# A change to a kernel

A Trainium2 kernel in raw Bass. Each change is traced through the code before it is run; then its result is given, and at the end why.

## The inputs

From the reference program:

~~~python
D_MODEL = 1024
BATCH = 1
SEQ = 256
DEPTH = 2
N_MIXERS = 2
N_ATTN_LAYERS = (DEPTH + 1) // 2
N_SGU_LAYERS = DEPTH // 2
N_HEADS = 16
N_KV_HEADS = 4
HEAD_DIM = 64
Q_PER_KV = N_HEADS // N_KV_HEADS
WINDOW = 128
BLOCK = 128
Q_DIM = N_HEADS * HEAD_DIM
KV_DIM = N_KV_HEADS * HEAD_DIM
QKV_DIM = Q_DIM + 2 * KV_DIM
ALIBI_MAX_BIAS = 8.0
CHUNK = 128
SGU_HALF = 3 * D_MODEL
N_SGU_GROUPS = 8
SGU_GROUP_DIM = SGU_HALF // N_SGU_GROUPS
D_FF = 2816
CONV_WIDTH = 3
EPS = 1e-6
DEPTH_2 = 1
D_SSM = D_MODEL
SSM_HEAD_DIM = 64
SSM_HEADS = D_SSM // SSM_HEAD_DIM
SSM_GROUPS = 2
SSM_STATE = 128
CONV_WIDTH_2 = 5
D_XBC = D_SSM + 2 * SSM_GROUPS * SSM_STATE
ATTN_HEAD_DIM = 64
ATTN_HEADS = D_MODEL // ATTN_HEAD_DIM
ATTN_KV_HEADS = 4
D_ATTN = ATTN_HEADS * ATTN_HEAD_DIM
D_KV = ATTN_KV_HEADS * ATTN_HEAD_DIM
D_MIX = D_SSM + D_ATTN
D_FF_2 = 4 * D_MODEL
IN_SIZES = (D_SSM, D_XBC, 2 * SSM_HEADS, D_ATTN, D_KV, D_KV)
D_IN = sum(IN_SIZES)
_drawn_inputs = setup_inputs
def setup_inputs(seed=0):
    out = dict(first_inputs(seed))
    for name, value in second_inputs(seed + 1).items():
        if name != "x":
            out[name + "_2"] = value
    return out
def setup_inputs(seed=0):
    import zlib
    import numpy as np
    out = dict(_drawn_inputs(seed))
    spreads = {}
    factors = {'sgu_ln_g': 3.365,
     'sgu_ln_b': 8.0,
     'ffn_conv_b': 3.192,
     'conv_b_2': 8.0,
     'd_skip_2': 5.5,
     'ssm_norm_2': 2.898,
     'attn_sink_2': 8.0,
     'norm_mlp_post_2': 3.059}
    for name, (base, spread) in spreads.items():
        noise = np.random.default_rng([zlib.crc32(name.encode()), seed]).standard_normal(out[name].shape)
        drawn = base * np.exp(spread * noise) if base else spread * noise
        out[name] = __import__('jax').numpy.asarray(drawn.astype(out[name].dtype))
    for name, factor in factors.items():
        out[name] = (out[name] * factor).astype(out[name].dtype)
    return out
~~~

## The kernel

This version passes the check below. Parts that the changes do not touch are left out, as marked.

~~~python
import math
from collections import namedtuple
import concourse.bass as bass
import numpy as np
from concourse import mybir
F32 = mybir.dt.float32
F32R = mybir.dt.float32r
ACT = mybir.ActivationFunctionType
ALU = mybir.AluOpType
AX = mybir.AxisListType
P = 128
SEQ = 256
TT = SEQ // P
D = 1024
KT = D // P
EPS = 1e-6
HEADS, KV_HEADS, DH = 16, 4, 64
# ... lines 18 to 21 left out
FT = 2816 // P
SG = 3072
SGT = SG // P
SGC = SG // 512
GROUPS = 8
XT = 1536 // P
MT = 4096 // P
RING = 6
UNIT = 1024
N_QKV1 = 0
N_WO1 = N_QKV1 + QT + KVT + 2
N_FFN0 = N_WO1 + KT
N_SGV = N_FFN0 + 3 * FT
N_SGU = N_SGV + 4 * SGC
N_SGO = N_SGU + SGT
N_FFN1 = N_SGO + SGT
N_XBC = N_FFN1 + 3 * FT
N_QKV2 = N_XBC + XT
# ... lines 40 to 47 left out
C_XBC = C_CONV + 2 * FT * 4
C_LN = C_XBC + XT * 6
COLS = C_LN + SGT * 2
M_SINK1, M_SINK2, M_BV, M_DTB, M_ALOG, M_SKIP, M_BS, MISC = np.cumsum(
    [0, HEADS, HEADS, KV_HEADS * DH, 2 * HEADS, 2 * HEADS, HEADS, GROUPS * P]).tolist()
T_ID, T_LE, T_GT, T_GE, T_LT, T_ONE, T_D1, T_D2, TABLES = np.cumsum(
    [0, P, P, P, P, P, P, 3 * P, 4 * P]).tolist()
FAR = 1e30
def build(nc, w, x_in, cols_in, misc_in, tables_in, rows_in, ws_in, wdt_in, out):
    def sb(name, shape, dt=F32):
        return nc.alloc_sbuf_tensor(name, shape, dt)
    def sem(name):
        return nc.alloc_semaphore(name)
    def signals(prefix, names):
        return namedtuple(prefix, names)(*(sem(f"{prefix}_{name}") for name in names.split()))
    raw = sb("raw", [P, RING, UNIT])
# ... lines 64 to 66 left out
    a_hi = sb("a_hi", [P, 2 * KT, SEQ], F32R)
    a_lo = sb("a_lo", [P, 2 * KT, SEQ], F32R)
    cols = sb("cols", [P, COLS])
    misc = sb("misc", [P, MISC])
    tab = sb("tab", [P, TABLES])
    row = sb("row", [P, 2, D])
    wdt = sb("wdt", [P, KT, 32])
    wdt_hi = sb("wdt_hi", [P, KT, 32], F32R)
    wdt_lo = sb("wdt_lo", [P, KT, 32], F32R)
    st = sb("st", [P, 96])
    pad = sb("pad", [P, 2, SEQ + 4])
    arena = sb("arena", [P, 16640])
    ps = nc.alloc_psum_tensor("ps", [P, 8, 512], F32)
    def cut(at, *shape):
        n = math.prod(shape)
        assert at + n <= 16640
        v = arena[:, at:at + n]
        if len(shape) == 1:
            return v
        names = "abcd"[:len(shape)]
        return v.rearrange(f"p ({' '.join(names)}) -> p {' '.join(names)}",
                           **{k: s for k, s in zip(names[1:], shape[1:])})
    ident, le, gt, ge, lt, one = (tab[:, o:o + P] for o in (T_ID, T_LE, T_GT, T_GE, T_LT, T_ONE))
    ybuf = cut(0, TT, D)
    junk = cut(2048, D)
    raw_loaded = [sem(f"raw_loaded{s}") for s in range(RING)]
# ... lines 93 to 99 stand in the diff
        s = n % RING
        act.wait_ge(raw_loaded[s], 16 * (n // RING + 1) + 16 * i)
        if n >= RING:
            act.wait_ge(unit_used, n - RING + 1 + RING * i)
        act.activation(w_hi[:, s, :], raw[:, s, :], ACT.Copy).then_inc(hi_done, 1)
    def lo_of(dve, n, i=0):
        s = n % RING
        dve.wait_ge(hi_done, n + 1 + RING * i)
        dve.tensor_tensor(w_lo[:, s, :], raw[:, s, :], w_hi[:, s, :].bitcast(F32),
                          ALU.subtract).then_inc(lo_done, 1)
    act_at, dve_at = [0], [0]
    def hi_to(act, n):
        while act_at[0] <= min(n, UNITS - 1):
            hi_of(act, act_at[0])
            act_at[0] += 1
    def lo_to(dve, n):
        while dve_at[0] <= min(n, UNITS - 1):
            lo_of(dve, dve_at[0])
            dve_at[0] += 1
    def three(pe, o, l_hi, l_lo, r_hi, r_lo, first, last):
# ... lines 120 to 137 stand in the diff
                mm = three(pe, o[tt], a_hi[:, k0 + k, t], a_lo[:, k0 + k, t],
                           w_hi[:, s, c], w_lo[:, s, c], k0 + k == 0, k0 + k == KT - 1)
        mm.then_inc(unit_used, 1)
    def accumulate(pe, n, slot, first, last, i=0):
        s = n % RING
        pe.wait_ge(lo_done, n + 1 + RING * i)
        for tt in range(TT):
            t = slice(tt * P, (tt + 1) * P)
            for a, b, f, z in ((a_hi, w_hi, first, False), (a_hi, w_lo, False, False),
                               (a_lo, w_hi, False, last)):
                for c in range(2):
                    mm = pe.matmul(ps[:, 2 * tt + c, :], a[:, slot, t],
                                   b[:, s, c * 512:(c + 1) * 512], start=f, stop=z)
        mm.then_inc(unit_used, 1)
    pre_sems = signals("pre", "sum mean root inv scaled turned hi lo")
    post_sems = signals("post", "sum mean root inv scaled turned hi lo")
    add_sems = signals("update", "biased term added")
    Norm = namedtuple("Norm", "n sum mean root inv scaled turned hi lo")
    Update = namedtuple("Update", "n post pre biased term added")
    def turn_pe(pe, q):
        for tt in range(TT):
            pe.wait_ge(q.scaled, TT * q.n + tt + 1)
            for k in range(KT):
                o = turned(k)[:, tt * P:(tt + 1) * P]
                mm = pe.transpose(o, ybuf[:, tt, k * P:(k + 1) * P], ident)
            mm.then_inc(q.turned, 1)
    def norm_act(act, q, view, done, c0):
        for tt in range(TT):
            act.wait_ge(*done(tt))
            if tt:
                act.wait_ge(q.sum, TT * q.n + tt)
            act.activation(junk[:, :], view(tt), ACT.Square,
                           accum_out=st[:, c0 + tt:c0 + tt + 1]).then_inc(q.sum, 1)
        act.wait_ge(q.mean, q.n + 1)
        act.activation(st[:, c0 + 4:c0 + 6], st[:, c0 + 2:c0 + 4], ACT.Sqrt).then_inc(q.root, 1)
    def norm_dve(dve, q, c0, width=D):
# ... lines 174 to 180 left out
        for tt in range(TT):
# ... lines 182 to 187 left out
    def halves_act(act, q, g):
        act.wait_ge(q.turned, TT * (q.n + 1))
        for k in range(KT):
            if k >= 4:
                act.wait_ge(q.lo, KT * q.n + k - 3)
            act.activation(a_hi[:, k, :], turned(k), ACT.Copy, scale=gain(g, k)).then_inc(q.hi, 1)
    def halves_dve(dve, q, g):
        dve.wait_ge(q.turned, TT * (q.n + 1))
        for k in range(KT):
            dve.wait_ge(q.hi, KT * q.n + k + 1)
            dve.scalar_tensor_tensor(a_lo[:, k, :], turned(k), gain(g, k),
                                     a_hi[:, k, :].bitcast(F32), ALU.mult,
                                     ALU.subtract).then_inc(q.lo, 1)
    def update(n, pre):
# ... lines 202 to 235 stand in the diff
    F_CV, F_GL, F_PR = cut(3072, 2, SEQ), cut(3584, 2, SEQ), cut(4096, 2, SEQ)
    def ffn_sems(name):
        return signals(name, "copied conv gelu product hi lo")
    def f_g(n0, t):
        return n0 + 3 * t - 1 if t else n0
    def f_out(n0, t):
        return n0 + 3 * FT - 1 if t == FT - 1 else n0 + 4 + 3 * t
    def ffn_in_pe(pe, f, n0, t, i=0, first=False):
        b = t % 2
        if not first:
# ... lines 246 to 256 stand in the diff
        with pe.Fori(0, (FT - 2) // 2) as i:
            for t in (2, 3):
                ffn_in_pe(pe, f, n0, t, i)
                pe.wait_ge(f.lo, t + 2 * i)
                accumulate(pe, f_out(n0, t - 1), KT + (t - 1) % 2, False, False, i)
        pe.wait_ge(f.lo, FT)
        accumulate(pe, f_out(n0, FT - 1), KT + (FT - 1) % 2, False, True)
    def ffn_act_step(act, f, n0, t, i, split):
        b = t % 2
# ... lines 266 to 272 stand in the diff
            act.wait_ge(f.product, t - 1 + 2 * i)
        act.activation(F_GL[:, b, :], F_CV[:, b, :], ACT.Gelu_apprx_tanh).then_inc(f.gelu, 1)
        split(1)
        act.wait_ge(f.product, t + 1 + 2 * i)
        if t >= 2:
            act.wait_ge(unit_used, f_out(n0, t - 2) + 1 + RING * i)
        act.activation(a_hi[:, KT + b, :], F_PR[:, b, :], ACT.Copy).then_inc(f.hi, 1)
        split(2)
    def ffn_dve_step(dve, f, n0, layer, t, i, split):
# ... lines 282 to 288 left out
        dve.tensor_scalar(F_CV[:, b, :], pad[:, b, 0:SEQ], col(0), col(3), ALU.mult,
                          ALU.add).then_inc(f.conv, 1)
        for k in (1, 2):
            dve.wait_ge(f.conv, 3 * t + k + 6 * i)
            dve.scalar_tensor_tensor(F_CV[:, b, :], pad[:, b, k:k + SEQ], col(k), F_CV[:, b, :],
                                     ALU.mult, ALU.add).then_inc(f.conv, 1)
        split(0)
# ... lines 296 to 302 stand in the diff
        dve.tensor_tensor(a_lo[:, KT + b, :], F_PR[:, b, :], a_hi[:, KT + b, :].bitcast(F32),
                          ALU.subtract).then_inc(f.lo, 1)
    def ffn_run(eng, step, half_of, half_to, at, n0):
# ... lines 306 to 312 left out
    def ffn_act(act, f, n0):
        ffn_run(act, lambda t, i, s: ffn_act_step(act, f, n0, t, i, s), hi_of, hi_to, act_at, n0)
    def ffn_dve(dve, f, n0, layer):
# ... lines 316 to 326 stand in the diff
        for j in range(QKT):
            lo_to(dve, n0 + j + 5)
            dve.wait_ge(unit_used, n0 + j + 1)
# ... lines 330 to 336 stand in the diff
            if biased:
                dve.tensor_tensor(A_V[:, tt, :], ps[:, 2 + tt, 0:256], misc[:, M_BV:M_BV + 256],
                                  ALU.add).then_inc(v_out, 1)
            else:
                dve.tensor_copy(A_V[:, tt, :], ps[:, 2 + tt, 0:256]).then_inc(v_out, 1)
        lo_to(dve, n0 + QKT + 1 + RING)
# ... lines 343 to 352 left out
    def attn_pe(pe, q, first, busy=None):
        seen, at, width = attn_plan(first)
        def scores(g):
            half = slice(64 * (g % 2), 64 * (g % 2) + 64)
            for r in range(REP):
                if g >= 1:
                    pe.wait_ge(q.biased, REP * (g - 1) + r + 1)
                for b in range(TT):
                    keys = seen[b]
                    mm = pe.matmul(ps[:, r, at[b]:at[b] + P * len(keys)],
# ... lines 363 to 366 left out
        def turn(g, r):
# ... lines 368 to 371 left out
            for j in range(width // P):
                mm = pe.transpose(ps[:, 4 + r % 2, j * P:(j + 1) * P],
                                  A_S[:, g % 2, r, j * P:(j + 1) * P], ident)
            mm.then_inc(q.turned, 1)
        def values(g, r):
# ... lines 377 to 381 left out
            for b in range(TT):
                for j, kb in enumerate(seen[b]):
                    c = at[b] + j * P
                    o = (r % 2) * SEQ + b * P
                    mm = pe.matmul(ps[half, 6 + r // 2, o:o + P],
# ... lines 387 to 404 left out
    def attn_act(act, q, first):
        seen, at, width = attn_plan(first)
# ... lines 407 to 426 left out
    def attn_dve(dve, q, first, m_sink):
        seen, at, width = attn_plan(first)
        dist = tab[:, T_D1:T_D1 + width] if first else tab[:, T_D2:T_D2 + width]
        def maxima(g):
# ... lines 431 to 447 left out
            two = lambda k: stat(k).rearrange("p (b r) -> p b r", b=TT)
# ... lines 449 to 464 left out
        for g in range(KV_HEADS):
# ... lines 466 to 468 left out
            for r in (0, 2):
                dve.wait_ge(q.turned, REP * g + r + 1)
                dve.tensor_copy(A_PT[:, 0, 0:width], ps[:, 4, 0:width]).then_inc(q.copied_even, 1)
            dve.wait_ge(q.hi, g + 1)
            half = slice(64 * (g % 2), 64 * (g % 2) + 64)
            t = KT + REP * (g // 2)
            dve.tensor_tensor(a_lo[half, t:t + REP, :],
                              ps[half, 6:8, :].rearrange("p a (b c) -> p (a b) c", b=2),
# ... lines 477 to 502 stand in the diff
        pe.wait_ge(g_sem.masked, 1)
# ... lines 504 to 512 stand in the diff
        for p in range(3):
            for k in range(2):
                features(pe, N_SGU + 2 * p + k, ps[:, 4 + p, k * SEQ:(k + 1) * SEQ])
        with pe.Fori(0, SGT // 6 - 1) as i:
            for p in range(3, 6):
                pe.wait_ge(g_sem.u, p - 2 + 3 * i)
                for k in range(2):
                    features(pe, N_SGU + 2 * p + k, ps[:, 4 + p % 3, k * SEQ:(k + 1) * SEQ], i)
# ... lines 521 to 540 stand in the diff
                       ACT.Copy).then_inc(g_sem.rows_out, 1)
        hi_to(act, N_SGV + 5)
        for c in range(SGC):
            hi_to(act, N_SGV + 4 * c + 8)
            for tt in range(TT):
                act.wait_ge(unit_used, N_SGV + 4 * c + 4)
# ... lines 547 to 550 left out
        def moments():
            act.wait_ge(g_sem.stat, 2)
            for tt in range(TT):
# ... lines 554 to 560 stand in the diff
            act.activation(lns[:, L_ROOT:L_ROOT + 2], lns[:, L_VAR:L_VAR + 2], ACT.Sqrt).then_inc(g_sem.root, 1)
        def pair(p, i, split):
            split(0)
            act.wait_ge(unit_used, N_SGU + 2 * p + 2 + 6 * i)
            dst = G_U[:, 2 * p:2 * p + 2, :] if isinstance(i, int) else G_U[:, bass.ds(2 * p + 6 * i, 2), :]
# ... lines 566 to 570 left out
        moments()
        with act.Fori(0, SGT // 6 - 1) as i:
            for p in range(3, 6):
# ... lines 574 to 606 stand in the diff
        dve.wait_ge(g_sem.v, 2 * SGC)
        dve.tensor_reduce(lns[:, L_TOT:L_TOT + 2], lns[:, L_SUM:L_SUM + 12].rearrange("p (a b) -> p a b", a=2),
                          AX.X, ALU.add).then_inc(g_sem.stat, 1)
        dve.wait_ge(g_sem.stat, 1)
        dve.tensor_scalar(lns[:, L_NEG:L_NEG + 2], lns[:, L_TOT:L_TOT + 2], -1.0 / SG, None,
                          ALU.mult).then_inc(g_sem.stat, 1)
# ... lines 613 to 617 left out
        dve.tensor_scalar(lns[:, L_VAR:L_VAR + 2], lns[:, L_VSUM:L_VSUM + 2], 1.0 / SG, EPS,
                          ALU.mult, ALU.add).then_inc(g_sem.stat, 1)
# ... lines 620 to 622 left out
        dve.tensor_tensor(lns[:, L_SHIFT:L_SHIFT + 2], lns[:, L_INV:L_INV + 2], lns[:, L_NEG:L_NEG + 2],
                          ALU.mult).then_inc(g_sem.stat, 1)
        with dve.Fori(0, SGT // 6 - 1) as i:
# ... lines 626 to 664 stand in the diff
            pool.tensor_tensor(G_AFF[:, b, :], G_AFF[:, b, :], misc[:, M_BS + g * P:M_BS + (g + 1) * P],
                               ALU.add).then_inc(g_sem.affine, 1)
        pool.wait_ge(g_sem.rows_out, 1)
        for j in range(SGT):
            affine(j)
    S_X, S_B, S_F = cut(6144, TT, D), cut(8192, TT, 256), cut(8704, 4, SEQ)
    S_XD, S_XDD, S_ST = cut(9728, 2, 512), cut(10752, 512), cut(11264, 2, 512)
    S_E, S_LA, S_CB, S_T = cut(12288, 4, 512), cut(14336, 2, 512), cut(15360, 2, 2, P), cut(15872, 512)
    S_CV, S_SL = cut(12288, 2, SEQ), cut(12800, 2, SEQ)
    S_Z = cut(6144, TT, D)
# ... lines 675 to 682 stand in the diff
                pe.wait_ge(x_sem.moved, j - 1)
            for tt in range(TT):
                mm = pe.transpose(ps[:, 6 + j % 2, tt * P:(tt + 1) * P],
                                  xbc_dst(j)[:, tt * P:(tt + 1) * P], ident)
            mm.then_inc(x_sem.turned, 1)
# ... lines 688 to 694 stand in the diff
    def xbc_act(act):
        def move(j):
            act.wait_ge(x_sem.turned, j + 1)
            dst = S_X[:, :, j * P:(j + 1) * P] if j < 8 else S_B[:, :, (j - 8) * P:(j - 7) * P]
            act.activation(dst, ps[:, 6 + j % 2, 0:SEQ].rearrange("p (a b) -> p a b", a=TT),
                           ACT.Copy).then_inc(x_sem.moved, 1)
        for j in range(XT):
            hi_to(act, N_XBC + j + 5)
# ... lines 703 to 709 stand in the diff
            if 2 <= j < 8:
                act.wait_ge(x_sem.turned, j - 1)
            act.activation(xbc_dst(j), S_CV[:, j % 2, :], ACT.Silu).then_inc(x_sem.silu, 1)
        move(XT - 3)
    def xbc_dve(dve):
        for j in range(XT):
# ... lines 716 to 723 left out
            for k in range(1, 5):
                dve.wait_ge(x_sem.conv, 5 * j + k)
                dve.scalar_tensor_tensor(S_CV[:, b, :], pad[:, b, k:k + SEQ], cols[:, c + k:c + k + 1],
                                         S_CV[:, b, :], ALU.mult, ALU.add).then_inc(x_sem.conv, 1)
    dts = sb("dts", [P, 12, 64])
    ex = sb("ex", [P, 4, HEADS])
    ea = sb("ea", [P, 32])
    d_sem = signals("dt", "w_loaded w_hi w_lo product step exp ln a sums decay")
    V_A, V_NEG, V_E, V_U, V_L, V_D, V_EQ, V_D2, V_RD, V_T, V_DT, V_DA = range(12)
    def dt_pe(pe):
        pe.wait_ge(d_sem.w_lo, 1)
# ... lines 735 to 748 stand in the diff
        act.wait_ge(d_sem.step, 2)
        act.activation(dts[:, V_E, :], dts[:, V_NEG, :], ACT.Exp).then_inc(d_sem.exp, 1)
        act.activation(ea[:, :], misc[:, M_ALOG:M_ALOG + 32], ACT.Exp).then_inc(d_sem.exp, 1)
        act.wait_ge(d_sem.step, 3)
# ... lines 753 to 759 stand in the diff
        row32 = lambda t, o: t[:, o:o + 32].rearrange("p (a b) -> p a b", a=1).to_broadcast([P, TT, 32])
        step = [0]
        def then(ins):
            ins.then_inc(d_sem.step, 1)
# ... lines 764 to 770 stand in the diff
        then(dve.tensor_scalar(v(V_D), v(V_U), 1.0, None, ALU.subtract))
        then(dve.tensor_scalar(v(V_EQ), v(V_U), 1.0, None, ALU.is_equal))
        then(dve.tensor_tensor(v(V_D2), v(V_D), v(V_EQ), ALU.add))
        then(dve.reciprocal(v(V_RD), v(V_D2)))
        then(dve.tensor_tensor(v(V_T), v(V_E), v(V_RD), ALU.mult))
        dve.wait_ge(d_sem.ln, 1)
# ... lines 777 to 794 left out
    def ssd_pe(pe):
        def diff(b):
# ... lines 797 to 799 left out
            for h in range(4):
                mm = pe.matmul(ps[:, 4 + b % 2, h * P:(h + 1) * P], S_LA[:, b % 2, h * P:(h + 1) * P],
# ... lines 802 to 810 left out
        def diagonal(j):
# ... lines 812 to 817 left out
            for h in range(4):
                o = (4 * q + h) * DH
                for d in range(2):
                    mm = pe.matmul(ps[:, c, o:o + DH], S_E[:, (2 * j + d) % 4, h * P:(h + 1) * P],
# ... lines 822 to 923 left out
        for tt in range(TT):
            dve.tensor_tensor(ybuf[:, tt, :], ybuf[:, tt, :], S_Z[:, tt, :], ALU.mult).then_inc(z_sem.gated, 1)
    M_PR, M_RL = cut(3072, 3, SEQ), cut(3840, 3, SEQ)
    m_sem = signals("mlp", "relu square hi lo")
    def m_up(t):
        return N_MLP + 2 * t - 1 if t else N_MLP
    def m_down(t):
        return N_MLP + 2 * MT - 1 if t == MT - 1 else N_MLP + 2 + 2 * t
    def mlp_in_pe(pe, t, i=0):
        if t >= 3:
# ... lines 934 to 941 stand in the diff
            accumulate(pe, m_down(t - 1), KT + (t - 1) % 3, t == 1, False)
        with pe.Fori(0, (MT - 5) // 3) as i:
            for t in (5, 6, 7):
                mlp_in_pe(pe, t, i)
                pe.wait_ge(m_sem.lo, t + 3 * i)
                accumulate(pe, m_down(t - 1), KT + (t - 1) % 3, False, False, i)
        pe.wait_ge(m_sem.lo, MT)
        accumulate(pe, m_down(MT - 1), KT + (MT - 1) % 3, False, True)
    def mlp_act(act):
        def step(t, i, split):
# ... lines 952 to 958 stand in the diff
                act.wait_ge(unit_used, m_down(t - 3) + 1 + RING * i)
            act.activation(a_hi[:, KT + t % 3, :], M_PR[:, t % 3, :], ACT.Copy).then_inc(m_sem.hi, 1)
            split(1)
        mlp_steps(act, step, hi_of, hi_to, act_at)
    def mlp_dve(dve):
        def step(t, i, split):
            dve.wait_ge(m_sem.relu, t + 1 + 3 * i)
# ... lines 966 to 984 left out
    first, mix = Norm(0, *pre_sems), Norm(5, *pre_sems)
    updates = [update(n, Norm(k, *pre_sems)) for n, k in enumerate((1, 2, 3, 4, 6, 7))]
    ffn = [ffn_sems("ffn0"), ffn_sems("ffn1")]
    at1, at2 = attn_sems("attn1"), attn_sems("attn2")
    x_rows = x_in.rearrange("(t p) d -> p t d", p=P)
    with nc.Block() as block:
        @block.sync
        def _(sp):
# ... lines 993 to 998 stand in the diff
                    sp.dma_start(raw[:, s, :], w[bass.ds(i * RING + RING + s, 1)].rearrange("a p n -> p (a n)")
                                 ).then_inc(raw_loaded[s], 16)
            sp.wait_ge(add_sems.added, 6 * TT)
            sp.dma_start(out.rearrange("(t p) d -> p t d", p=P), x[:]).then_inc(out_done, 16)
            sp.wait_ge(out_done, 16)
        @block.gpsimd
        def _(pool):
            def load_row(r):
                pool.dma_start(row[:, r % 2, :], rows_in[r:r + 1, :].to_broadcast([P, D])).then_inc(row_loaded[r % 2], 16)
            def updated(u):
                pool.wait_ge(add_sems.added, TT * (u + 1))
# ... lines 1010 to 1017 stand in the diff
            load_row(2)
            updated(0)
            load_row(3)
            updated(1)
            load_row(4)
            sgu_pool(pool)
            updated(2)
            load_row(5)
            updated(3)
            load_row(6)
            ssd_pool(pool)
# ... lines 1029 to 1044 stand in the diff
            update_act(act, updates[0], N_FFN0 - 1, 1, True)
            act.wait_ge(pad_ready, 1)
            ffn_act(act, ffn[0], N_FFN0)
            update_act(act, updates[1], N_SGV - 1, 2, False)
# ... lines 1049 to 1063 left out
            update_act(act, updates[4], N_MLP - 1, 5, False)
            mlp_act(act)
            update_act(act, updates[5], UNITS - 1, None, False)
        @block.vector
# ... lines 1068 to 1078 stand in the diff
            ffn_dve(dve, ffn[0], N_FFN0, 0)
            update_dve(dve, updates[1], N_SGV - 1, 2, 2, None)
            sgu_dve(dve)
            update_dve(dve, updates[2], N_FFN1 - 1, 3, 3, None)
# ... lines 1083 to 1092 left out
            attn_dve(dve, at2, False, M_SINK2)
            lo_to(dve, N_MLP - 1)
            update_dve(dve, updates[4], N_MLP - 1, 5, 5, None)
            mlp_dve(dve)
# ... lines 1097 to 1106 stand in the diff
                accumulate(pe, N_WO1 + k, KT + k, k == 0, k == KT - 1)
            turn_pe(pe, updates[0].pre)
            ffn_pe(pe, ffn[0], N_FFN0, updates[0].pre)
            turn_pe(pe, updates[1].pre)
            sgu_pe(pe, updates[1].pre)
            turn_pe(pe, updates[2].pre)
            ffn_pe(pe, ffn[1], N_FFN1, updates[2].pre)
            turn_pe(pe, updates[3].pre)
# ... lines 1115 to 1121 stand in the diff
            ssd_pe(pe)
            z_pe(pe)
            turn_pe(pe, mix)
            ready(pe, mix)
            attn_pe(pe, at2, False)
            pe.wait_ge(at2.lo, KV_HEADS)
# ... lines 1128 to 1141 left out
def as_tokens(m, width):
    k, n = m.shape
    nk = UNIT // width
# ... lines 1145 to 1161 left out
    before = np.where(f > p, p + P - f, FAR)
# ... lines 1163 to 1178 left out
def layouts(v):
# ... lines 1180 to 1205 left out
    cols = np.concatenate([*(tiles(g) for g in gains), tiles(bq[:D][order]), tiles(bq[D:D + 256]), conv, xc, ln], 1)
    misc = np.concatenate([v["attn_sinks"][0], v["attn_sink_2"][0], bq[D + 256:], v["dt_bias_2"].ravel(),
# ... lines 1208 to 1211 left out
    wdt = dt.reshape(KT, P, 32).transpose(1, 0, 2)
    arrays = dict(w=w, x=v["x"][0], cols=cols, misc=misc, tables=tables(), rows=rows, ws=ws, wdt=wdt)
    return {k: np.ascontiguousarray(a) for k, a in arrays.items()}
~~~

## The check

Each version is built for the chip and then run in the instruction-level simulator with its race detector on. The run must end, and the outputs must be finite and agree with the reference within bounds. A version can fail by a data race, a semaphore race, a deadlock, NaN or inf, wrong values, a read of memory that it has not written, or a refusal by the build. The simulator fills memory that was never written with NaN and refuses most reads of bytes that still belong to an earlier tile. The race detector takes semaphore waits and drains, with what follows from them, as order. Queue order serves between TensorE's matmuls and transposes, except in the row-tile case below; on another engine it does not order a compute instruction's write after an earlier compute instruction's read, whatever the distance. It also counts as data races, when nothing orders them, two engines on one PSUM bank and 32-partition quadrant, reads included; two matmuls from different row tiles of one tiling mode into one bank and quadrant; and two Pool instructions in which different Q7 cores both read or both write the same 16 partitions, the cores being counted from each operand's start partition. A wait on an engine's compute instruction covers its earlier compute instructions. Most reads of SBUF or PSUM bytes last written under another tensor's name are refused, padding included.

## Change 1, to the kernel above

~~~diff
--- before.py
+++ after.py
@@ -93,7 +93,8 @@
     hi_done = sem("hi_done")
     lo_done = sem("lo_done")
     unit_used = sem("unit_used")
-    x_loaded, const_loaded, ws_loaded = sem("x_loaded"), sem("const_loaded"), sem("ws_loaded")
+    x_loaded, ident_loaded, cols_loaded = sem("x_loaded"), sem("ident_loaded"), sem("cols_loaded")
+    const_loaded, ws_loaded = sem("const_loaded"), sem("ws_loaded")
     row_loaded = [sem("row_loaded0"), sem("row_loaded1")]
     out_done, pad_ready = sem("out_done"), sem("pad_ready")
     def hi_of(act, n, i=0):
@@ -120,18 +121,22 @@
         pe.matmul(o, l_hi, r_hi, start=first, stop=False)
         pe.matmul(o, l_hi, r_lo, start=False, stop=False)
         return pe.matmul(o, l_lo, r_hi, start=False, stop=last)
-    def features(pe, n, o, i=0):
+    def features(pe, n, o, i=0, pre=None):
         s = n % RING
         pe.wait_ge(lo_done, n + 1 + RING * i)
         for k in range(KT):
+            if pre is not None:
+                pe.wait_ge(pre.lo, KT * pre.n + k + 1)
             c = slice(k * P, (k + 1) * P)
             mm = three(pe, o, w_hi[:, s, c], w_lo[:, s, c], a_hi[:, k, :], a_lo[:, k, :],
                        k == 0, k == KT - 1)
         mm.then_inc(unit_used, 1)
-    def tokens(pe, n, o, k0, nk, width, i=0):
+    def tokens(pe, n, o, k0, nk, width, i=0, pre=None):
         s = n % RING
         pe.wait_ge(lo_done, n + 1 + RING * i)
         for k in range(nk):
+            if pre is not None:
+                pe.wait_ge(pre.lo, KT * pre.n + k0 + k + 1)
             c = slice(k * width, (k + 1) * width)
             for tt in range(TT):
                 t = slice(tt * P, (tt + 1) * P)
@@ -202,34 +207,42 @@
         return Update(n, Norm(n, *post_sems), pre, *add_sems)
     acc = [ps[:, 2 * tt:2 * tt + 2, :].rearrange("p a b -> p (a b)") for tt in range(TT)]
     def update_act(act, u, n_last, g, bias):
+        hi_to(act, n_last + RING - 1)
         if bias:
             norm_act(act, u.post, lambda tt: ybuf[:, tt, :], lambda tt: (u.biased, tt + 1), 0)
         else:
-            norm_act(act, u.post, lambda tt: acc[tt], lambda tt: (unit_used, n_last + 1), 0)
-        hi_to(act, n_last + RING)
+            norm_act(act, u.post, lambda tt: acc[tt],
+                     lambda tt: (u.term, TT * u.n + 1) if tt else (unit_used, n_last + 1), 0)
         if g is None:
             return
         norm_act(act, u.pre, lambda tt: x[:, tt, :], lambda tt: (u.added, TT * u.n + tt + 1), 8)
         halves_act(act, u.pre, g)
     def update_dve(dve, u, n_last, g, r, bias):
+        lo_to(dve, n_last + RING - 1)
+        dve.wait_ge(row_loaded[r % 2], 16 * (r // 2 + 1))
+        dve.wait_ge(unit_used, n_last + 1)
         if bias is not None:
-            dve.wait_ge(unit_used, n_last + 1)
             dve.wait_ge(row_loaded[bias % 2], 16 * (bias // 2 + 1))
             for tt in range(TT):
                 dve.tensor_tensor(ybuf[:, tt, :], acc[tt], row[:, bias % 2, :],
                                   ALU.add).then_inc(u.biased, 1)
+            for tt in range(TT):
+                dve.wait_ge(u.post.sum, TT * u.n + tt + 1)
+                dve.tensor_tensor(ybuf[:, tt, :], ybuf[:, tt, :], row[:, r % 2, :],
+                                  ALU.mult).then_inc(u.term, 1)
+        else:
+            for n, tt in enumerate((1, 0)):
+                if n:
+                    dve.wait_ge(u.post.sum, TT * u.n + 1)
+                dve.tensor_tensor(ybuf[:, tt, :], acc[tt], row[:, r % 2, :], ALU.mult).then_inc(u.term, 1)
         norm_dve(dve, u.post, 0)
-        dve.wait_ge(row_loaded[r % 2], 16 * (r // 2 + 1))
+        dve.wait_ge(u.term, TT * (u.n + 1))
         for tt in range(TT):
-            dve.scalar_tensor_tensor(ybuf[:, tt, :], ybuf[:, tt, :] if bias is not None else acc[tt],
-                                     st[:, 6 + tt:7 + tt], row[:, r % 2, :], ALU.mult,
-                                     ALU.mult).then_inc(u.term, 1)
-            dve.wait_ge(u.term, TT * u.n + tt + 1)
-            dve.tensor_tensor(x[:, tt, :], x[:, tt, :], ybuf[:, tt, :], ALU.add).then_inc(u.added, 1)
+            dve.scalar_tensor_tensor(x[:, tt, :], ybuf[:, tt, :], st[:, 6 + tt:7 + tt], x[:, tt, :],
+                                     ALU.mult, ALU.add).then_inc(u.added, 1)
         dve.wait_ge(u.added, TT * (u.n + 1))
         if g is None:
             return
-        lo_to(dve, n_last + RING)
         norm_dve(dve, u.pre, 8)
         scale_dve(dve, u.pre, 8, x)
         halves_dve(dve, u.pre, g)
@@ -246,11 +259,13 @@
             pe.wait_ge(f.product, t - 1 + 2 * i)
         features(pe, f_g(n0, t), ps[:, 4 + b, 0:SEQ], i)
         features(pe, f_g(n0, t) + 1, ps[:, 6 + b, 0:SEQ], i)
+    def f_banks(t, i):
+        return (0, 1) if t == 0 and isinstance(i, int) else (4 + t % 2, 6 + t % 2)
     def ready(pe, q):
         pe.wait_ge(q.lo, KT * (q.n + 1))
     def ffn_pe(pe, f, n0, pre):
-        ready(pe, pre)
-        ffn_in_pe(pe, f, n0, 0, first=True)
+        for n in range(2):
+            features(pe, n0 + n, ps[:, n, 0:SEQ], pre=pre)
         ffn_in_pe(pe, f, n0, 1, first=True)
         pe.wait_ge(f.lo, 1)
         accumulate(pe, f_out(n0, 0), KT, True, False)
@@ -266,7 +281,7 @@
         act.wait_ge(unit_used, f_g(n0, t) + 1 + RING * i)
         if t >= 2:
             act.wait_ge(f.conv, 3 * t - 3 + 6 * i)
-        act.activation(pad[:, b, 2:2 + SEQ], ps[:, 4 + b, 0:SEQ], ACT.Copy).then_inc(f.copied, 1)
+        act.activation(pad[:, b, 2:2 + SEQ], ps[:, f_banks(t, i)[0], 0:SEQ], ACT.Copy).then_inc(f.copied, 1)
         split(0)
         act.wait_ge(f.conv, 3 * t + 3 + 6 * i)
         if t >= 2:
@@ -296,7 +311,7 @@
         split(1)
         dve.wait_ge(f.gelu, t + 1 + 2 * i)
         dve.wait_ge(unit_used, f_g(n0, t) + 2 + RING * i)
-        dve.tensor_tensor(F_PR[:, b, :], F_GL[:, b, :], ps[:, 6 + b, 0:SEQ],
+        dve.tensor_tensor(F_PR[:, b, :], F_GL[:, b, :], ps[:, f_banks(t, i)[1], 0:SEQ],
                           ALU.mult).then_inc(f.product, 1)
         split(2)
         dve.wait_ge(f.hi, t + 1 + 2 * i)
@@ -316,11 +331,13 @@
         ffn_run(dve, lambda t, i, s: ffn_dve_step(dve, f, n0, layer, t, i, s), lo_of, lo_to, dve_at, n0)
     A_Q, A_K, A_V = cut(3072, QT, SEQ), cut(5120, KVT, SEQ), cut(5632, TT, KV_HEADS * DH)
     QKT = QT + KVT
-    def qkv_pe(pe, n0, qk_out, v_out):
+    def qk_bank(j):
+        return 4 + j % 4 if j else 0
+    def qkv_pe(pe, n0, qk_out, pre=None):
         for j in range(QKT):
             if j >= 4:
                 pe.wait_ge(qk_out, j - 3)
-            features(pe, n0 + j, ps[:, 4 + j % 4, 0:SEQ])
+            features(pe, n0 + j, ps[:, qk_bank(j), 0:SEQ], pre=pre if j == 0 else None)
         for h in range(2):
             tokens(pe, n0 + QKT + h, [ps[:, 2, 0:256], ps[:, 3, 0:256]], 4 * h, 4, 256)
     def qkv_dve(dve, n0, qk_out, v_out, biased):
@@ -330,7 +347,7 @@
             dst = A_Q[:, j, :] if j < QT else A_K[:, j - QT, :]
             scale = DH ** -0.5 if j < QT else 1.0
             bias = cols[:, C_BQK + j:C_BQK + j + 1] if biased else 0.0
-            dve.tensor_scalar(dst, ps[:, 4 + j % 4, 0:SEQ], bias, scale, ALU.add,
+            dve.tensor_scalar(dst, ps[:, qk_bank(j), 0:SEQ], bias, scale, ALU.add,
                               ALU.mult).then_inc(qk_out, 1)
         dve.wait_ge(unit_used, n0 + QKT + 2)
         for tt in range(TT):
@@ -477,26 +494,26 @@
                               a_hi[half, t:t + REP, :].bitcast(F32), ALU.subtract).then_inc(q.lo, 1)
     G_V, G_U = cut(0, TT, SG), cut(TT * SG, SGT, SEQ)
     G_WS, G_R = cut(12288, GROUPS, P), cut(13312, GROUPS, P)
-    G_VN, G_AFF, G_SV, G_PR = cut(14336, 2, TT, P), cut(14848, 2, P), cut(15104, 2, SEQ), cut(15616, 2, SEQ)
+    G_VN, G_AFF, G_PR = cut(14336, 3, TT, P), cut(15104, 3, P), cut(15488, 3, SEQ)
     lns = sb("lns", [P, 40])
     L_SUM, L_SQ, L_TOT, L_NEG, L_VSUM, L_VAR, L_ROOT, L_INV, L_SHIFT = 0, 12, 24, 26, 28, 30, 32, 34, 36
     g_sem = signals("sgu", "v u masked rows rows_out stat square root vn mixed affine gated product hi lo")
-    VB = (4, 6, 2)
-    def sgu_v_pe(pe, c, first=False):
+    VB = (2, 4, 6)
+    def sgu_v_pe(pe, c, first=False, pre=None):
         if not first:
             pe.wait_ge(g_sem.v, 2 * (c - 2))
         b = VB[c % 3]
         for k in range(4):
-            tokens(pe, N_SGV + 4 * c + k, [ps[:, b, :], ps[:, b + 1, :]], 2 * k, 2, 512)
+            tokens(pe, N_SGV + 4 * c + k, [ps[:, b, :], ps[:, b + 1, :]], 2 * k, 2, 512, pre=pre)
     def sgu_spatial(pe, j, i=0):
         pe.wait_ge(g_sem.vn, 2 * j + 2 + 12 * i)
-        if j >= 2:
-            pe.wait_ge(g_sem.gated, j - 1 + 6 * i)
+        if j >= 3:
+            pe.wait_ge(g_sem.gated, j - 2 + 6 * i)
         for c in range(TT):
             g = j // 3
             rhs = G_WS[:, g, :] if isinstance(i, int) else \
                 G_WS[:, bass.ds(g + 2 * i, 1), :].rearrange("p a t -> p (a t)")
-            mm = pe.matmul(ps[:, 4 + j % 2, c * P:(c + 1) * P], G_VN[:, j % 2, c, :], rhs,
+            mm = pe.matmul(ps[:, 4 + j % 3, c * P:(c + 1) * P], G_VN[:, j % 3, c, :], rhs,
                            start=True, stop=True)
         mm.then_inc(g_sem.mixed, 1)
     def sgu_pe(pe, pre):
@@ -504,9 +521,8 @@
         for h in range(2):
             mm = pe.matmul(ps[:, h, :], one, G_WS[:, 4 * h:4 * h + 4, :], start=True, stop=True)
         mm.then_inc(g_sem.rows, 1)
-        ready(pe, pre)
         for c in range(3):
-            sgu_v_pe(pe, c, first=True)
+            sgu_v_pe(pe, c, first=True, pre=None if c else pre)
         for c in range(3, 6):
             sgu_v_pe(pe, c)
         pe.wait_ge(g_sem.v, 2 * SGC)
@@ -521,20 +537,18 @@
         pe.wait_ge(g_sem.u, SGT // 2)
         def out_tile(j, i=0):
             pe.wait_ge(g_sem.lo, j + 1 + 6 * i)
-            accumulate(pe, N_SGO + j, KT + j % 2, j == 0, j == SGT - 1, i)
-        sgu_spatial(pe, 0)
-        sgu_spatial(pe, 1)
+            accumulate(pe, N_SGO + j, KT + j % 3, j == 0, j == SGT - 1, i)
+        for j in range(3):
+            sgu_spatial(pe, j)
         out_tile(0)
         with pe.Fori(0, 3) as i:
             for j in range(1, 7):
-                sgu_spatial_loop(pe, j + 1, i)
+                sgu_spatial(pe, j + 2, i)
                 out_tile(j, i)
         for j in range(19, SGT):
-            if j + 1 < SGT:
-                sgu_spatial(pe, j + 1)
+            if j + 2 < SGT:
+                sgu_spatial(pe, j + 2)
             out_tile(j)
-    def sgu_spatial_loop(pe, j, i):
-        sgu_spatial(pe, j, i)
     def sgu_act(act):
         act.wait_ge(g_sem.rows, 1)
         act.activation(G_R.rearrange("p a b -> p (a b)"), ps[:, 0:2, :].rearrange("p a b -> p (a b)"),
@@ -554,7 +568,7 @@
                 for c in range(SGC):
                     if tt or c:
                         act.wait_ge(g_sem.square, SGC * tt + c)
-                    act.activation(G_PR.rearrange("p a b -> p (a b)"), G_V[:, tt, c * 512:(c + 1) * 512],
+                    act.activation(G_PR[:, 0:2, :].rearrange("p a b -> p (a b)"), G_V[:, tt, c * 512:(c + 1) * 512],
                                    ACT.Square, bias=lns[:, L_NEG + tt:L_NEG + tt + 1],
                                    accum_out=lns[:, L_SQ + 6 * tt + c:L_SQ + 6 * tt + c + 1]).then_inc(g_sem.square, 1)
             act.wait_ge(g_sem.stat, 4)
@@ -574,33 +588,36 @@
                 pair(p, i, lambda j, p=p: hi_of(act, N_SGU + 2 * p + 6 + j, i))
         act_at[0] = N_SGO + 6
         def vn(j, i=0):
-            if j >= 2:
-                act.wait_ge(g_sem.mixed, j - 1 + 6 * i)
+            if j >= 3:
+                act.wait_ge(g_sem.mixed, j - 2 + 6 * i)
             for tt in range(TT):
                 src = G_V[:, tt, j * P:(j + 1) * P] if isinstance(i, int) else \
                     G_V[:, tt, bass.ds(j * P + 6 * P * i, P)]
-                act.activation(G_VN[:, j % 2, tt, :], src, ACT.Identity,
+                act.activation(G_VN[:, j % 3, tt, :], src, ACT.Identity,
                                bias=lns[:, L_SHIFT + tt:L_SHIFT + tt + 1],
                                scale=lns[:, L_INV + tt:L_INV + tt + 1]).then_inc(g_sem.vn, 1)
         def high(j, i=0):
             act.wait_ge(g_sem.product, j + 1 + 6 * i)
-            if j >= 2:
-                act.wait_ge(unit_used, N_SGO + j - 1 + 6 * i)
-            act.activation(a_hi[:, KT + j % 2, :], G_PR[:, j % 2, :], ACT.Copy).then_inc(g_sem.hi, 1)
+            if j >= 3:
+                act.wait_ge(unit_used, N_SGO + j - 2 + 6 * i)
+            act.activation(a_hi[:, KT + j % 3, :], G_PR[:, j % 3, :], ACT.Copy).then_inc(g_sem.hi, 1)
         act.wait_ge(g_sem.stat, 6)
-        vn(0)
-        vn(1)
-        high(0)
+        for j in range(4):
+            if j == 3:
+                high(0)
+            vn(j)
+        high(1)
         with act.Fori(0, 3) as i:
             for j in range(1, 7):
-                vn(j + 1, i)
-                high(j, i)
+                vn(j + 3, i)
+                high(j + 1, i)
                 hi_of(act, N_SGO + j + 5, i)
         act_at[0] = N_SGO + 24
         for j in range(19, SGT):
+            if j + 3 < SGT:
+                vn(j + 3)
             if j + 1 < SGT:
-                vn(j + 1)
-            high(j)
+                high(j + 1)
             hi_to(act, N_SGO + j + 5)
     def sgu_dve(dve):
         lo_to(dve, N_SGV + 4 * SGC - 1 + 6)
@@ -626,39 +643,48 @@
             for n in range(12, 18):
                 lo_of(dve, N_SGU + n, i)
         dve_at[0] = N_SGO + 6
-        def gate(j, i, split):
-            b = j % 2
+        def gate(j, i=0):
+            b = j % 3
             c = C_LN + 2 * j
             g = cols[:, c:c + 1] if isinstance(i, int) else cols[:, bass.ds(c + 12 * i, 1)]
             u = G_U[:, j, :] if isinstance(i, int) else \
                 G_U[:, bass.ds(j + 6 * i, 1), :].rearrange("p a t -> p (a t)")
             dve.wait_ge(g_sem.mixed, j + 1 + 6 * i)
             dve.wait_ge(g_sem.affine, 2 * j + 2 + 12 * i)
-            dve.scalar_tensor_tensor(G_SV[:, b, :].rearrange("p (c t) -> p c t", c=TT),
+            if j >= 3:
+                dve.wait_ge(g_sem.lo, j - 2 + 6 * i)
+            dve.scalar_tensor_tensor(G_PR[:, b, :].rearrange("p (c t) -> p c t", c=TT),
                                      ps[:, 4 + b, 0:SEQ].rearrange("p (c t) -> p c t", c=TT), g,
                                      G_AFF[:, b:b + 1, :].to_broadcast([P, TT, P]), ALU.mult,
                                      ALU.add).then_inc(g_sem.gated, 1)
             dve.wait_ge(g_sem.gated, j + 1 + 6 * i)
-            dve.tensor_tensor(G_PR[:, b, :], G_SV[:, b, :], u, ALU.mult).then_inc(g_sem.product, 1)
-            split()
+            dve.tensor_tensor(G_PR[:, b, :], G_PR[:, b, :], u, ALU.mult).then_inc(g_sem.product, 1)
+        def low(j, i=0):
             dve.wait_ge(g_sem.hi, j + 1 + 6 * i)
-            dve.tensor_tensor(a_lo[:, KT + b, :], G_PR[:, b, :], a_hi[:, KT + b, :].bitcast(F32),
-                              ALU.subtract).then_inc(g_sem.lo, 1)
-        gate(0, 0, lambda: None)
+            dve.tensor_tensor(a_lo[:, KT + j % 3, :], G_PR[:, j % 3, :],
+                              a_hi[:, KT + j % 3, :].bitcast(F32), ALU.subtract).then_inc(g_sem.lo, 1)
+        gate(0)
+        gate(1)
+        low(0)
+        gate(2)
+        low(1)
         with dve.Fori(0, 3) as i:
             for j in range(1, 7):
-                gate(j, i, lambda: lo_of(dve, N_SGO + j + 5, i) if j > 1 else None)
-                if j == 1:
-                    lo_of(dve, N_SGO + 6, i)
+                gate(j + 2, i)
+                lo_of(dve, N_SGO + j + 5, i)
+                low(j + 1, i)
         dve_at[0] = N_SGO + 24
         for j in range(19, SGT):
-            gate(j, 0, lambda: None)
+            if j + 2 < SGT:
+                gate(j + 2)
             lo_to(dve, N_SGO + j + 5)
+            if j + 1 < SGT:
+                low(j + 1)
     def sgu_pool(pool):
         def affine(j):
-            b, c, g = j % 2, C_LN + 2 * j + 1, j // 3
-            if j >= 2:
-                pool.wait_ge(g_sem.gated, j - 1)
+            b, c, g = j % 3, C_LN + 2 * j + 1, j // 3
+            if j >= 3:
+                pool.wait_ge(g_sem.gated, j - 2)
             pool.tensor_tensor(G_AFF[:, b, :], G_R[:, g, :], cols[:, c:c + 1].to_broadcast([P, P]),
                                ALU.mult).then_inc(g_sem.affine, 1)
             pool.wait_ge(g_sem.affine, 2 * j + 1)
@@ -675,8 +701,9 @@
     x_sem = signals("xbc", "copied conv silu turned moved")
     def xbc_dst(j):
         return S_SL[:, j % 2, :] if j < 8 else S_F[:, j - 8, :]
+    def x_bank(j):
+        return 4 + j % 2 if j else 0
     def xbc_pe(pe, pre):
-        ready(pe, pre)
         def turn(j):
             pe.wait_ge(x_sem.silu, j + 1)
             if j >= 2:
@@ -688,7 +715,7 @@
         for j in range(XT):
             if j >= 2:
                 pe.wait_ge(x_sem.copied, j - 1)
-            features(pe, N_XBC + j, ps[:, 4 + j % 2, 0:SEQ])
+            features(pe, N_XBC + j, ps[:, x_bank(j), 0:SEQ], pre=None if j else pre)
             if j >= 2:
                 turn(j - 2)
         pe.wait_ge(x_sem.copied, XT)
@@ -703,7 +730,7 @@
             act.wait_ge(unit_used, N_XBC + j + 1)
             if j >= 2:
                 act.wait_ge(x_sem.conv, 5 * (j - 1))
-            act.activation(pad[:, j % 2, 2:2 + SEQ], ps[:, 4 + j % 2, 0:SEQ], ACT.Copy).then_inc(x_sem.copied, 1)
+            act.activation(pad[:, j % 2, 2:2 + SEQ], ps[:, x_bank(j), 0:SEQ], ACT.Copy).then_inc(x_sem.copied, 1)
             if j >= 3:
                 move(j - 3)
             act.wait_ge(x_sem.conv, 5 * j + 5)
@@ -735,14 +762,14 @@
         for tt in range(TT):
             t = slice(tt * P, (tt + 1) * P)
             for k in range(KT):
-                mm = three(pe, ps[:, 0, 32 * tt:32 * tt + 32], a_hi[:, k, t], a_lo[:, k, t],
+                mm = three(pe, ps[:, 1, 32 * tt:32 * tt + 32], a_hi[:, k, t], a_lo[:, k, t],
                            wdt_hi[:, k, :], wdt_lo[:, k, :], k == 0, k == KT - 1)
         mm.then_inc(d_sem.product, 1)
     def dt_sums_pe(pe):
         pe.wait_ge(d_sem.step, 12)
         da = dts[:, V_DA, :].rearrange("p (a b) -> p a b", a=TT)
         for n, (m, c, d) in enumerate(((gt, 0, 0), (lt, 1, 1), (ge, 0, 1), (le, 1, 0))):
-            mm = pe.matmul(ps[:, 0, 128 + 16 * n:144 + 16 * n], m, da[:, c, 16 * d:16 * d + 16],
+            mm = pe.matmul(ps[:, 1, 128 + 16 * n:144 + 16 * n], m, da[:, c, 16 * d:16 * d + 16],
                            start=True, stop=True)
         mm.then_inc(d_sem.sums, 1)
     def dt_act(act):
@@ -753,7 +780,7 @@
         act.activation(dts[:, V_L, :], dts[:, V_U, :], ACT.Ln).then_inc(d_sem.ln, 1)
     def decay_act(act):
         act.wait_ge(d_sem.sums, 1)
-        act.activation(ex[:, :, :].rearrange("p a b -> p (a b)"), ps[:, 0, 128:192], ACT.Exp).then_inc(d_sem.decay, 1)
+        act.activation(ex[:, :, :].rearrange("p a b -> p (a b)"), ps[:, 1, 128:192], ACT.Exp).then_inc(d_sem.decay, 1)
     def dt_dve(dve):
         v = lambda k: dts[:, k, :]
         two = lambda k: v(k).rearrange("p (a b) -> p a b", a=TT)
@@ -764,7 +791,7 @@
             step[0] += 1
             dve.wait_ge(d_sem.step, step[0])
         dve.wait_ge(d_sem.product, 1)
-        then(dve.tensor_tensor(two(V_A), ps[:, 0, 0:64].rearrange("p (a b) -> p a b", a=TT), row32(misc, M_DTB), ALU.add))
+        then(dve.tensor_tensor(two(V_A), ps[:, 1, 0:64].rearrange("p (a b) -> p a b", a=TT), row32(misc, M_DTB), ALU.add))
         then(dve.scalar_tensor_tensor(v(V_NEG), v(V_A), -1.0, v(V_A), ALU.mult, ALU.min))
         dve.wait_ge(d_sem.exp, 2)
         then(dve.tensor_scalar(v(V_U), v(V_E), 1.0, None, ALU.add))
@@ -934,8 +961,7 @@
             pe.wait_ge(m_sem.relu, t - 2 + 3 * i)
         features(pe, m_up(t), ps[:, 4 + t % 3, 0:SEQ], i)
     def mlp_pe(pe, pre):
-        ready(pe, pre)
-        mlp_in_pe(pe, 0)
+        features(pe, m_up(0), ps[:, 0, 0:SEQ], pre=pre)
         for t in (1, 2, 3, 4):
             mlp_in_pe(pe, t)
             pe.wait_ge(m_sem.lo, t)
@@ -952,7 +978,7 @@
             act.wait_ge(unit_used, m_up(t) + 1 + RING * i)
             if t >= 3:
                 act.wait_ge(m_sem.square, t - 2 + 3 * i)
-            act.activation(M_RL[:, t % 3, :], ps[:, 4 + t % 3, 0:SEQ], ACT.Relu).then_inc(m_sem.relu, 1)
+            act.activation(M_RL[:, t % 3, :], ps[:, 4 + t % 3 if t else 0, 0:SEQ], ACT.Relu).then_inc(m_sem.relu, 1)
             split(0)
             act.wait_ge(m_sem.square, t + 1 + 3 * i)
             if t >= 3:
@@ -993,6 +1019,10 @@
             sp.dma_start(x[:], x_rows).then_inc(x_loaded, 16)
             for s in range(RING):
                 sp.dma_start(raw[:, s, :], w[s]).then_inc(raw_loaded[s], 16)
+                if s == 2:
+                    sp.dma_start(misc[:], misc_in.to_broadcast([P, MISC])).then_inc(const_loaded, 16)
+            sp.dma_start(tab[:, P:], tables_in[:, P:]).then_inc(const_loaded, 16)
+            sp.dma_start(wdt[:], wdt_in).then_inc(const_loaded, 16)
             with sp.Fori(0, UNITS // RING - 1) as i:
                 for s in range(RING):
                     sp.wait_ge(lo_done, s + 1 + RING * i)
@@ -1010,8 +1040,9 @@
             pool.memset(pad[:], 0.0).then_inc(pad_ready, 1)
             load_row(0)
             load_row(1)
+            pool.wait_ge(const_loaded, 48)
+            pool.dma_start(G_WS, ws_in).then_inc(ws_loaded, 16)
             pool.wait_ge(ws_loaded, 16)
-            pool.wait_ge(const_loaded, 64)
             pool.tensor_tensor(G_WS, G_WS, le.rearrange("p (a b) -> p a b", a=1).to_broadcast([P, GROUPS, P]),
                                ALU.mult).then_inc(g_sem.masked, 1)
             pool.wait_ge(updates[0].biased, TT)
@@ -1029,16 +1060,15 @@
             updated(4)
         @block.scalar
         def _(act):
-            act.dma_start(cols[:], cols_in).then_inc(const_loaded, 16)
-            act.dma_start(tab[:], tables_in).then_inc(const_loaded, 16)
-            act.dma_start(misc[:], misc_in.to_broadcast([P, MISC])).then_inc(const_loaded, 16)
-            act.dma_start(wdt[:], wdt_in).then_inc(const_loaded, 16)
-            act.dma_start(G_WS, ws_in).then_inc(ws_loaded, 16)
+            act.dma_start(ident, tables_in[:, T_ID:T_ID + P]).then_inc(ident_loaded, 16)
+            act.dma_start(cols[:], cols_in).then_inc(cols_loaded, 16)
             norm_act(act, first, lambda tt: x[:, tt, :], lambda tt: (x_loaded, 16), 8)
+            hi_to(act, 1)
+            act.wait_ge(cols_loaded, 16)
+            halves_act(act, first, 0)
             hi_to(act, 5)
-            act.wait_ge(const_loaded, 64)
+            act.wait_ge(const_loaded, 48)
             act.activation(wdt_hi[:], wdt[:], ACT.Copy).then_inc(d_sem.w_hi, 1)
-            halves_act(act, first, 0)
             hi_to(act, N_WO1 + RING - 1)
             attn_act(act, at1, True)
             hi_to(act, N_FFN0 - 1)
@@ -1068,11 +1098,13 @@
         def _(dve):
             norm_dve(dve, first, 8)
             scale_dve(dve, first, 8, x)
-            lo_to(dve, 5)
+            lo_to(dve, 1)
+            dve.wait_ge(cols_loaded, 16)
+            halves_dve(dve, first, 0)
+            dve.wait_ge(const_loaded, 48)
+            qkv_dve(dve, N_QKV1, at1.qk, at1.v, True)
             dve.wait_ge(d_sem.w_hi, 1)
             dve.tensor_tensor(wdt_lo[:], wdt[:], wdt_hi[:].bitcast(F32), ALU.subtract).then_inc(d_sem.w_lo, 1)
-            halves_dve(dve, first, 0)
-            qkv_dve(dve, N_QKV1, at1.qk, at1.v, True)
             attn_dve(dve, at1, True, M_SINK1)
             lo_to(dve, N_FFN0 - 1)
             update_dve(dve, updates[0], N_FFN0 - 1, 1, 1, 0)
@@ -1097,10 +1129,9 @@
             update_dve(dve, updates[5], UNITS - 1, None, 6, None)
         @block.tensor
         def _(pe):
-            pe.wait_ge(const_loaded, 64)
+            pe.wait_ge(ident_loaded, 16)
             turn_pe(pe, first)
-            ready(pe, first)
-            qkv_pe(pe, N_QKV1, at1.qk, at1.v)
+            qkv_pe(pe, N_QKV1, at1.qk, first)
             attn_pe(pe, at1, True)
             pe.wait_ge(at1.lo, KV_HEADS)
             for k in range(KT):
@@ -1115,7 +1146,7 @@
             xbc_pe(pe, updates[3].pre)
             dt_pe(pe)
             pe.wait_ge(x_sem.moved, XT - 2)
-            qkv_pe(pe, N_QKV2, at2.qk, at2.v)
+            qkv_pe(pe, N_QKV2, at2.qk)
             dt_sums_pe(pe)
             pe.wait_ge(at2.qk, QKT)
             pe.wait_ge(at2.v, TT)
~~~

### Trace

1. Hunks in order.
- Semaphores: `ident_loaded`, `cols_loaded` are new.
- `features`/`tokens` gain `pre`, a per-slice wait on `pre.lo`.
- `update_act`/`update_dve`: halves moved first, one unit fewer; row product before the norm; x updated in one op.
- FFN: tile 0 uses banks 0 and 1. QKV and XBC tile 0 use bank 0.
- SGU: `G_VN`, `G_AFF`, `G_PR` become three deep, `G_SV` is gone, `VB` is (2,4,6), spatial runs two tiles ahead and vn three.
- dt moves from bank 0 to bank 1. MLP tile 0 uses bank 0.
- Loads: misc, rest of tab and wdt on SP; ident and cols on ACT; `G_WS` on Pool. Start order changes on ACT, DVE, PE.

2. Loads. `const_loaded` now has three DMAs, total 48, and every wait asks for 48, so no partial count is read. PE waits `ident_loaded, 16`, and its first instruction needs only `ident`. Its later tables: `one` comes after `g_sem.masked`, which Pool raised after `const_loaded, 48`; gt, lt, ge, le come after `d_sem.step, 12`, raised by DVE after its own 48. Pool reads `cols` in `affine` without a direct wait, but `g_sem.rows_out` comes from ACT, which earlier passed `cols_loaded, 16`. `G_WS` is masked after `ws_loaded, 16`. All readers are covered.

3. Startup deadlock? ACT: norm, hi 0 and 1, halves, hi 2 to 5. DVE: norm, scale, lo 0 and 1 (hi_done 2), halves. PE: `turn_pe`, then unit 0 needs lo_done 1 and pre.lo 1..8. ACT halves k=4 waits q.lo 1, which DVE gives. Then `qkv_dve` j=0 wants lo 5, and ACT reaches hi 5 with no unit wait. hi 6 needs unit_used 1, which PE gives. DVE waits `w_hi` only after qkv, and ACT issues that op before hi 6. Progress holds.

4. Tile 0 beside `turned`. The definition of `turned` is left out. Eight 256-wide tiles fill four banks, and the old SGU code writes rows into banks 0 and 1 after `turn_pe` before any `ready`; the upper banks 4-7 fit the printed use. Tile 0 now goes to bank 0 (FFN 0 and 1, SGU 2 and 3) while ACT and DVE read `turned`. The next tile goes to 4-7 only after k=7 waited KT*(n+1), and each lo follows its hi, so both readers are finished. In SGU, `tokens` for k=3 has k0=6, so its last wait is KT*n+8. The same bound results.

5. Do banks 0-3 still have accumulator readers then? `turn_pe` waits `scaled`, which DVE raises after all terms and after post sums. Both readers of acc precede it.

6. Update without bias, n=1. Both engines wait unit_used. DVE reads acc[1] (banks 2,3) while ACT reads acc[0] (banks 0,1). DVE then waits post.sum 3 and reads acc[0]; ACT waits term 3 and reads acc[1]. At no time do both read one bank. This matters because the Trainium skill's PSUM page counts read against read as a collision. term rises by two per update in both branches, so TT*n+1 is the first increment. No cross-wait cycle: ACT's first Square waits unit_used and no `term`, and DVE's first product waits its row and unit_used and no post.sum.

7. Update 0, with bias. ybuf is written, ACT squares it after `biased` tt+1, DVE multiplies in place after post.sum tt+1. That orders the write after ACT's read and, through ACT, after the bias add. `term` 2 is awaited before x is written. The inverse in st is produced in `norm_dve`, whose lines are left out; the old update also read it straight after that call. Rows: update 0 reads row 1 in slot 1, Pool reloads slot 0 after both biased; `load_row(3)` waits added 2, after the product with row 1. Row 2 is awaited with 32, row 6 with 64 (loads 0,2,4,6). The result acc*row*inv+x is algebraically the old one.

8. One unit fewer is prepared: up to n_last+5, or n0+4. For n=n_last+5, hi waits unit_used n_last, which PE reaches without the update. Who then prepares n0+5? SGU has `hi_to(act, N_SGV + 5)`, XBC `N_XBC + j + 5`. `ffn_run` and `mlp_steps` are left out; they take `half_to`, which fills from the counter. Nothing printed shows a gap.

9. FFN tile 0. ACT copies bank 0, DVE multiplies from bank 1, then accumulate of out 0 starts in banks 0-3 after f.lo 1, which follows hi, product and copied. t=1 uses 5 and 7. Symbolic trips have t>=2, as the `t >= 2` guards in the step need. MLP likewise: lo 1 follows relu 1, and `4 + t % 3 if t else 0` parses as the intended choice.

10. QKV. `qk_bank(4)` is 4 and j=5 reuses 5 after qk_out 2. Attention scores later use bank 0; they need the K tiles, written after qk_out 9, so DVE's read of tile 0 is over. Their wait is in left-out lines for at1; for at2 `at2.qk, QKT` is printed.

11. XBC and dt. The second qkv tile 0 writes bank 0 while DVE may still read dt in bank 1: a separate bank. XBC tile 0 in bank 0 was copied before `copied, XT`. The sums in bank 1 wait step 12, after DVE's read of 0:64. ACT's decay read of bank 1 must precede SSD's first use of that bank; those lines are left out, so this remains a residual risk.

12. SGU space: `G_VN` 14336+768=15104, `G_AFF` +384=15488, `G_PR` +768=16256, below 16640. `moments` writes 15488..16000, clear of Pool's early `G_AFF`.

13. SGU slot reuse. vn(3) waits mixed 1; high(3) waits unit_used N_SGO+1; spatial(3) waits gated 1; affine(3) waits gated 1; gate(3) waits lo 1, which also covers ACT's read of `G_PR`. Each names tile j-3. Six per trip keeps j%3 constant.

14. SGU liveness. Start: ACT vn 0-2, high 0, vn 3, high 1; DVE gate 0, 1, low 0, gate 2, low 1; PE spatial 0-2, out 0. Trip 0, j=1: PE spatial 3 (vn 8 done), out 1 (lo 2 done); ACT vn 4 (mixed 2), high 2 (product 3), hi N_SGO+6 (unit_used N_SGO+1, by out 0); DVE gate 3 (mixed 4), lo +6, low 2. Middle, j: gate j+2 needs spatial j+2, after out j-1, needing lo j, finished two steps before. hi j+5 needs out j-1 too. No cycle.

15. Ends. Trip 2, j=6: vn 21, high 19, gate 20, low 19, spatial 20, out 18. Tail j=19: vn 22, high 20, gate 21, low 20, spatial 21, out 19. j=20: vn 23, gate 22. j=21: gate 23, high 22. j=22: high 23, low 23. j=23: out 23. Group for spatial in the loop: 8//3+4=6 for tile 20, correct. lo_of covers N_SGO+6..23.

16. SGU v banks: c=0 in 2,3, c=1 in 4,5, c=2 in 6,7, c=3 waits v 2. Rows stay in 0,1. ACT's read of `VB` is left out.

17. Weighing: no printed line leaves a race, cycle or wrong index. The riskiest new access is DVE and ACT sharing acc in `update_dve`, closed by `(u.term, TT * u.n + 1)` and `u.post.sum, TT * u.n + 1`. Unseen SSD banks beside dt bank 1 are the main doubt. The forecast is a pass.

Verdict before the run: it passes the check (chance of passing: 80 in 100).

### Result

The version passed the check.

## Why change 1 passed

A near version failed with a data race:

~~~text
PsumBankConflict: PSUM bank conflict (core 0): DVE READ(ps) and the earlier PE WRITE(ps) both use PSUM bank 0, partitions 0-31, and nothing orders them: the earlier instruction is PE instruction #4808 and engine DVE is only synchronized with PE instructions through #4790.
Prior Instruction I-6240 :  PE Matmult out=[dt.float32@ps_set:[[4096, 128], [1, 256]]] in=[dt.float32r@a_hi_set+1280:[[4096, 128], [1, 256]], dt.float32r@w_lo_set+2688:[[6144, 128], [1, 128]]] start_tensor_calc=False stop_tensor_calc=False tile_size=(128, 128) tile_position=(0, 0) 
[cut]
~~~

From that version to this one (the hunks that bear on the fault; 5 others are left out):

~~~diff
--- before.py
+++ after.py
@@ -766,5 +763,5 @@
             t = slice(tt * P, (tt + 1) * P)
             for k in range(KT):
-                mm = three(pe, ps[:, 0, 32 * tt:32 * tt + 32], a_hi[:, k, t], a_lo[:, k, t],
+                mm = three(pe, ps[:, 1, 32 * tt:32 * tt + 32], a_hi[:, k, t], a_lo[:, k, t],
                            wdt_hi[:, k, :], wdt_lo[:, k, :], k == 0, k == KT - 1)
         mm.then_inc(d_sem.product, 1)
@@ -773,5 +770,5 @@
         da = dts[:, V_DA, :].rearrange("p (a b) -> p a b", a=TT)
         for n, (m, c, d) in enumerate(((gt, 0, 0), (lt, 1, 1), (ge, 0, 1), (le, 1, 0))):
-            mm = pe.matmul(ps[:, 0, 128 + 16 * n:144 + 16 * n], m, da[:, c, 16 * d:16 * d + 16],
+            mm = pe.matmul(ps[:, 1, 128 + 16 * n:144 + 16 * n], m, da[:, c, 16 * d:16 * d + 16],
                            start=True, stop=True)
         mm.then_inc(d_sem.sums, 1)
@@ -784,5 +781,5 @@
     def decay_act(act):
         act.wait_ge(d_sem.sums, 1)
-        act.activation(ex[:, :, :].rearrange("p a b -> p (a b)"), ps[:, 0, 128:192], ACT.Exp).then_inc(d_sem.decay, 1)
+        act.activation(ex[:, :, :].rearrange("p a b -> p (a b)"), ps[:, 1, 128:192], ACT.Exp).then_inc(d_sem.decay, 1)
     def dt_dve(dve):
         v = lambda k: dts[:, k, :]
@@ -795,5 +792,5 @@
             dve.wait_ge(d_sem.step, step[0])
         dve.wait_ge(d_sem.product, 1)
-        then(dve.tensor_tensor(two(V_A), ps[:, 0, 0:64].rearrange("p (a b) -> p a b", a=TT), row32(misc, M_DTB), ALU.add))
+        then(dve.tensor_tensor(two(V_A), ps[:, 1, 0:64].rearrange("p (a b) -> p a b", a=TT), row32(misc, M_DTB), ALU.add))
         then(dve.scalar_tensor_tensor(v(V_NEG), v(V_A), -1.0, v(V_A), ALU.mult, ALU.min))
         dve.wait_ge(d_sem.exp, 2)
~~~

The easiest place to break was bank 0 in the second QKV. `qk_bank` moves tile 0 from bank 4 to bank 0. After `dt_pe`, PE waits only for `x_sem.moved`, an ACT count, before `qkv_pe(pe, N_QKV2, at2.qk)`. Nothing there waits for DVE's first read in `dt_dve`. What keeps it right is that dt now lives in bank 1: `ps[:, 1, 32 * tt:32 * tt + 32]`, the read `ps[:, 1, 0:64]`, and the sums and decay at 128 to 191. The sums wait for `d_sem.step, 12`, which follows that read.

The near version kept all four accesses in bank 0. Its message names a DVE read and a PE write of 256 columns in bank 0, with `a_hi` offset 1280 (slice 5) and `w_lo` offset 2688 (2 · 1024 + 640: ring slot 2, slice 5). N_QKV2 is 236 and 236 % 6 = 2, so the write is the third product (`l_lo` with `r_hi`) of slice 5 in QKV tile 0, the tile's 18th matmul. The DVE read is the first in `dt_dve`: DVE is synchronized through #4790, and 4808 - 18 = 4790 is the last dt product, which `d_sem.product` signals. The rule, unordered engines on one bank and quadrant, stands in the check and the Trainium skill's PSUM page. Before the change tile 0 used bank 4, which protected dt in bank 0.

The trace in hindsight. Step 11 decided it: "a separate bank" is the exact reason, though step 17 ranked the shared accumulator, closed in step 6, as the riskier access.

Step 10 is false in "K tiles, written after qk_out 9": the K tiles are j = 8 and 9, so the first raises 9 itself, after 8 earlier increments. DVE's read of tile 0 is still earlier, so the conclusion stands.

Steps 4, 7, 8, 10, 11 and 16 rested partly on left-out lines (`turned`, `norm_dve`, `ffn_run`, attention waits, SSD banks, the reader of `VB`). The pass settles those doubts for the simulator, the SSD use of bank 1 included; no chip run is shown.

To carry over. When a tile is moved into another PSUM bank so that it can start earlier, list every other user of that bank near each call of the shared helper, and find the wait that orders the other engine's last read before the new write. Disjoint timing in the first call says nothing about the second.
